# A change to a kernel

A Trainium2 kernel in Tile for eight cores. Each change is traced through the code before it is run; then its result is given, and at the end why.

## The inputs

From the reference program:

~~~python
D_MODEL = 1024
BATCH = 1
SEQ = 2048
DEPTH = 1
MEM_LEN = 256
ATT_WIDTH = D_MODEL // 2
HEAD_DIM = 64
N_ATT_HEADS = ATT_WIDTH // HEAD_DIM
CONV_WIDTH = D_MODEL - ATT_WIDTH
CONV_K = 3
DILATED_PATTERNS = ((128, 1), (512, 4), (2048, 16))
N_MEM_HEADS = 4
MEM_HEAD_DIM = D_MODEL // N_MEM_HEADS
D_FF = 4 * D_MODEL
NORM_EPS = 1e-6
NEG_INF = -1e30
IN_COLS = 3 * ATT_WIDTH + 3 * CONV_WIDTH
kernel_name = "hybrid_dilated_attn_shortconv_block"
_drawn_inputs = setup_float32
def setup_float32(seed: int = 0) -> dict:
    key = jax.random.key(0)
    ks = jax.random.split(key, 17)
    f32 = jnp.float32
    def dense(k, fan_in, shape, gain=1.0):
        return jax.random.normal(k, shape, f32) * (gain * fan_in ** -0.5)
    def gain(k, n):
        return 1.0 + 0.02 * jax.random.normal(k, (n,), f32)
    return {
        "x": jax.random.normal(ks[0], (BATCH, SEQ, D_MODEL), f32),
        "mem": jax.random.normal(ks[1], (BATCH, MEM_LEN, D_MODEL), f32),
        "g_mix": gain(ks[2], D_MODEL),
        "w_in": dense(ks[3], D_MODEL, (D_MODEL, IN_COLS)),
        "conv_w": dense(ks[4], CONV_K, (CONV_K, CONV_WIDTH)),
        "g_attn_out": gain(ks[5], ATT_WIDTH),
        "g_conv_out": gain(ks[6], CONV_WIDTH),
        "w_out": dense(ks[7], D_MODEL, (D_MODEL, D_MODEL), 0.5),
        "g_xattn": gain(ks[8], D_MODEL),
        "g_mem": gain(ks[9], D_MODEL),
        "w_q_mem": dense(ks[10], D_MODEL, (D_MODEL, D_MODEL)),
        "w_kv_mem": dense(ks[11], D_MODEL, (D_MODEL, 2 * D_MODEL)),
        "w_o_mem": dense(ks[12], D_MODEL, (D_MODEL, D_MODEL), 0.5),
        "g_mlp": gain(ks[13], D_MODEL),
        "w_up": dense(ks[14], D_MODEL, (D_MODEL, D_FF)),
        "w_down": dense(ks[15], D_FF, (D_FF, D_MODEL), 0.5),
        "g_final": gain(ks[16], D_MODEL),
    }
def setup_float32(seed=0):
    import zlib
    import numpy as np
    out = dict(_drawn_inputs(seed))
    spreads = {}
    factors = {'g_mix': 3.424,
     'g_attn_out': 8.0,
     'g_conv_out': 8.0,
     'g_xattn': 8.0,
     'g_mem': 8.0,
     'g_mlp': 4.941,
     'g_final': 2.866}
    for name, (base, spread) in spreads.items():
        noise = np.random.default_rng([zlib.crc32(name.encode()), seed]).standard_normal(out[name].shape)
        drawn = base * np.exp(spread * noise) if base else spread * noise
        out[name] = __import__('jax').numpy.asarray(drawn.astype(out[name].dtype))
    for name, factor in factors.items():
        out[name] = (out[name] * factor).astype(out[name].dtype)
    return out
def setup_inputs():
    return {k: jnp.asarray(v).astype(jnp.bfloat16) for k, v in setup_float32(0).items()}
~~~

## The kernel

This version passes the check below. Parts that the changes do not touch are left out, as marked.

~~~python
import concourse.bass as bass
from concourse import mybir
from concourse.libnrt import PhysicalAddress
from concourse.replica_groups import get_dma_mask_from_physical, logical_to_physical_core_id
bf = mybir.dt.bfloat16
f32 = mybir.dt.float32
hf = mybir.dt.float16
PRE = 1.0 / 16
LN16 = 2.772588722239781
LN8 = 2.0794415416798357
A = mybir.ActivationFunctionType
Op = mybir.AluOpType
AX = mybir.AxisListType
CORES = ("core_a", "core_b", "hbm")
GROUPS = [list(range(8))]
EPS = 1e-6
NEG = -1e30
BIG = 3e38
KB = 1024
def to_root(tc, cc, sem, gall, t, src):
    for arm in tc.SwitchCoreId([mybir.EngineType.Pool], n=256):
        rank = arm.logical % 8
# ... lines 23 to 33 left out
        if rank == 0:
            cc.wait_inc(sem, total, acquire=[gall[:, t]])
def input_shard_spec():
    return {"x": (None, CORES, None), "w_kv_mem": (None, CORES)}
def kernel(tc, ins, outs):
    nc = tc.nc
    V, S, G, T = nc.vector, nc.scalar, nc.gpsimd, nc.tensor
    with (
# ... lines 42 to 47 left out
        tc.tile_pool(name="dr", bufs=1, space=bass.MemoryType.DRAM) as dr,
    ):
        def mmt(shape=(128, 512), dt=f32):
            return pm.tile(list(shape), dt, name="mm", tag="mm")
        def att(shape=(128, 512), dt=f32):
            return pa.tile(list(shape), dt, name="oo", tag="oo")
        def cvt(shape=(128, 512), dt=f32):
            return pc.tile(list(shape), dt, name="cv", tag="cv")
        def gate(dma, inst):
            tc.add_manual_dep(dma.ins, inst.ins.name,
                              mybir.DependencyInfo(mybir.DependencyClass.Sync, mybir.DependencyReason.DATA),
                              reason="pace")
        S.preload_act_table_set("natural_log_exp_and_others")
        xn = [el.tile([128, 1024], bf, name=f"xn{t}", offset=t * 2 * KB) for t in range(2)]
        gmx = sb.tile([8, 128], bf, name="gmx")
        gst = sb.tile([40, 128], bf, name="gst")
        ga = sb.tile([128, 4], bf, name="ga")
        nc.sync.dma_start(out=gmx[:], in_=ins["g_mix"].rearrange("(a b) -> a b", b=128))
        for t in range(2):
            nc.sync.dma_start(out=xn[t][:], in_=ins["x"][0, t * 128:(t + 1) * 128, :])
        def load_win(g, deps=(None, None)):
            w = wp.tile([128, 8, 512], bf, name=f"win{g}", offset=g * 8 * KB)
            for h in range(2):
                d = nc.sync.dma_start(out=w[:, h * 4:(h + 1) * 4, :],
                                      in_=ins["w_in"].rearrange("(k p) n -> p k n", p=128)[:, h * 4:(h + 1) * 4, g * 512:(g + 1) * 512])
                if deps[h] is not None:
                    gate(d, deps[h])
            return w
        win = [load_win(g) for g in range(3)]
        mn = [el.tile([128, 1024], bf, name=f"mn{t}", offset=(4 + t * 2) * KB) for t in range(2)]
        for t in range(2):
            nc.sync.dma_start(out=mn[t][:], in_=ins["mem"][0, t * 128:(t + 1) * 128, :])
        wkv = wp.tile([128, 8, 256], bf, name="wkv", offset=108 * KB)
# ... lines 81 to 87 left out
        ident = sb.tile([128, 128], bf, name="ident")
        G.memset(ident[:], 0.0)
        G.affine_select(out=ident[:], in_=ident[:], pattern=[[-1, 128]], compare_op=Op.not_equal,
                        fill=1.0, base=0, channel_multiplier=1)
        ones = sb.tile([128, 128], bf, name="ones")
        V.memset(ones[:], 1.0)
        wrm = sb.tile([128, 512], bf, name="wrm")
        V.memset(wrm[:], 0.0)
        epsc = sb.tile([128, 1], f32, name="epsc")
        V.memset(epsc[:], EPS)
        ln16 = sb.tile([128, 3], f32, name="ln16")
# ... lines 99 to 101 left out
        identh = sb.tile([128, 128], hf, name="identh")
# ... lines 103 to 106 left out
        mb = sb.tile([128, 256], f32, name="mb")
        G.memset(mb[:], 0.0)
        G.affine_select(out=mb[:, 0:128], in_=mb[:, 0:128], pattern=[[1, 128]],
                        compare_op=Op.is_ge, fill=NEG, base=0, channel_multiplier=-1)
        G.affine_select(out=mb[:, 128:256], in_=mb[:, 128:256], pattern=[[-1, 128]],
                        compare_op=Op.is_ge, fill=NEG, base=0, channel_multiplier=1)
        mb3 = sb.tile([128, 4, 128], bf, name="mb3")
        G.memset(mb3[:], 0.0)
        G.affine_select(out=mb3[:], in_=mb3[:], pattern=[[0, 4], [-1, 128]],
                        compare_op=Op.is_ge, fill=NEG, base=0, channel_multiplier=1)
        em = sb.tile([128, 2, 256], bf, name="em")
        G.memset(em[:], BIG)
        G.affine_select(out=em[:, :, 0:128], in_=em[:, :, 0:128], pattern=[[0, 2], [1, 128]],
                        compare_op=Op.is_ge, fill=0.0, base=0, channel_multiplier=-1)
        G.affine_select(out=em[:, :, 128:256], in_=em[:, :, 128:256], pattern=[[0, 2], [-1, 128]],
                        compare_op=Op.is_ge, fill=0.0, base=0, channel_multiplier=1)
        um = sb.tile([128, 4], bf, name="um")
        G.memset(um[:], 1.0)
        G.affine_select(out=um[:], in_=um[:], pattern=[[-32, 4]], compare_op=Op.is_ge, fill=0.0,
                        base=0, channel_multiplier=1)
        G.affine_select(out=um[:], in_=um[:], pattern=[[32, 4]], compare_op=Op.is_ge, fill=0.0,
                        base=31, channel_multiplier=-1)
        bm = sb.tile([128, 32], bf, name="bm")
        with nc.allow_low_precision("exact 0/1 sums"):
            V.tensor_reduce(out=bm[:], in_=ident[:].rearrange("p (u v) -> p v u", u=4), axis=AX.X, op=Op.add)
        hs = sb.tile([8, 128], bf, name="hs")
        G.memset(hs[:], 1.0)
        G.affine_select(out=hs[:], in_=hs[:], pattern=[[1, 128]], compare_op=Op.is_ge, fill=0.0,
                        base=0, channel_multiplier=-16)
        G.affine_select(out=hs[:], in_=hs[:], pattern=[[-1, 128]], compare_op=Op.is_ge, fill=0.0,
                        base=15, channel_multiplier=16)
        hm = sb.tile([128, 8, 2], f32, name="hm")
        V.memset(hm[:], 1.0)
        V.memset(hm[:, 0:1, :], 0.0)
        qa = wp.tile([68, 2048], hf, name="qa", offset=48 * KB)
        ka = wp.tile([68, 2048], hf, name="ka", offset=52 * KB)
        vT = wp.tile([64, 2048], hf, name="vT", offset=56 * KB)
        osr = wp.tile([65, 2048], hf, name="osr", offset=60 * KB)
        va = wp.tile([128, 3, 16, 65], hf, name="va", offset=112 * KB)
        kvall = wp.tile([128, 8, 2, 256], hf, name="kvall", offset=119 * KB)
        R4 = qa[64:68, :].rearrange("p (n u j) -> p n u j", n=4, u=4)
        dg = sb.tile([128, 4, 128], hf, name="dg")
        V.memset(dg[64:68], 1.0)
        G.affine_select(out=dg[64:68], in_=dg[64:68], pattern=[[1, 4], [0, 128]], compare_op=Op.is_equal,
                        fill=0.0, base=0, channel_multiplier=-1)
        V.memset(ka[64:68, :], 1.0)
        V.memset(va[:, :, :, 64:65], 1.0)
        gT = sb.tile([128, 48], f32, name="gT")
        tg = cvt((128, 1024), bf)
        T.transpose(tg[:, 0:8], gmx[:], ident[0:8, 0:8])
        V.tensor_scalar(gT[:, 0:8], tg[:, 0:8], PRE, None, op0=Op.mult)
        g_mix, g_xat, g_mlp, g_mem, g_cvo = (gT[:, 0:8], gT[:, 8:16], gT[:, 16:24], gT[:, 24:32], gT[:, 32:36])
        cw = gT[:, 36:48].rearrange("p (t c) -> p t c", t=3)
        def gb(g, a, b, n):
            return g[:, a:b].unsqueeze(2).to_broadcast([128, b - a, n])
        def bc(r, n):
            return r.unsqueeze(1).to_broadcast([r.shape[0], n, r.shape[1]])
        def rstd(name, sqt, nch, d, shape=256, pre=False, tag="rst"):
            ps = cvt()
            for k in range(nch):
                T.matmul(ps[:, 0:shape], ones[:], sqt[:, k, :], start=(k == 0), stop=(k == nch - 1))
            r = sb.tile([128, shape], f32, name=name, tag=tag, bufs=2 if tag == "rst" else 1)
            S.activation(r[:], ps[:, 0:shape], A.Ln, bias=epsc[:], scale=1.0 / d)
            if pre == 2:
                rq = sb.tile([128, shape], f32, name=name + "q")
                S.activation(rq[:], r[:], A.Exp, scale=-0.5, bias=ln16[:, 1:2])
                S.activation(r[:], r[:], A.Exp, scale=-0.5, bias=ln16[:, 0:1])
                return r, rq
            if pre:
                S.activation(r[:], r[:], A.Exp, scale=-0.5, bias=ln16[:, 0:1])
            else:
                S.activation(r[:], r[:], A.Exp, scale=-0.5)
            return r
        xg = sb.tile([128, 8, 258], hf, name="xg", tag="t1")
        sq = sb.tile([128, 8, 256], bf, name="sq", tag="t2")
        xT = sb.tile([128, 8, 256], bf, name="xT", tag="t4")
        for j in range(2):
            tp = mmt((128, 4, 256), bf)
            for kk in range(4):
                for t in range(2):
                    k = 4 * j + kk
                    T.transpose(tp[:, kk, t * 128:(t + 1) * 128], xn[t][:, k * 128:(k + 1) * 128], ident[:])
            V.tensor_tensor(xg[:, 4 * j:4 * j + 4, 2:258], tp[:], gb(g_mix, 4 * j, 4 * j + 4, 256), op=Op.mult)
            S.activation(sq[:, 4 * j:4 * j + 4, :], tp[:], A.Square)
            S.activation(xT[:, 4 * j:4 * j + 4, :], tp[:], A.Copy)
        r1, r1q = rstd("r1", sq, 8, 1024, pre=2, tag="r1")
        hx = sb.tile([128, 8, 2], hf, name="hx")
        V.tensor_tensor(hx[:], xg[:, :, 256:258], bc(r1[:, 254:256], 8), op=Op.mult)
        hall = sb.tile([128, 8, 8, 2], hf, name="hall")
        col1 = tc.collective(replica_groups=GROUPS, shared_outs=[hall[:], qa[:], ka[:], vT[:], kvall[:]], sems=5)
        cc = col1.__enter__()
        inc = cc.remote_dma_broadcast_einops(hall[:], hx[:], remote_sem=cc.sems[3], repeat="R p k t -> S p R k t")
        dsts, evs = [qa, ka, vT], []
        for g in range(3):
            sr = el.tile([128, 4, 256], hf, name=f"src{g}", offset=(8 + g * 2) * KB)
            ps = [mmt((128, 2, 256)) for _ in range(2)]
            for k in range(8):
                wv = win[g][:, k, :].rearrange("p (m c) -> p c m", c=4)
                for c in range(4):
                    T.matmul(ps[c // 2][:, c % 2, :], wv[:, c, :], xg[:, k, 2:258],
                             start=(k == 0 and c % 2 == 0), stop=(k == 7 and c % 2 == 1), skip_group_check=True)
            for j in range(2):
                ev = V.tensor_tensor(sr[:, 2 * j:2 * j + 2, :], ps[j][:], bc((r1q if g == 0 else r1)[:], 2), op=Op.mult)
            evs.append(ev)
            cc.remote_dma_broadcast_einops(
                dsts[g][0:64, :].rearrange("p (r t) -> p r t", r=8), sr[:],
                remote_sem=cc.sems[g], rearrange="R (S j) c t -> S (c j) R t")
        cc.wait_inc(cc.sems[3], inc, acquire=[hall[:]])
        for g in range(3):
            cc.wait_inc(cc.sems[g], inc, acquire=[dsts[g][:]])
        w_cg = load_win(4, (evs[1], None))
        w_xc = load_win(5, (evs[2], None))
        w_bg = load_win(3)
        wout = wp.tile([128, 8, 1024], bf, name="wout", offset=64 * KB)
        nc.sync.dma_start(out=wout[:, 4:8, :],
                          in_=ins["w_out"][512:1024].rearrange("(c p) n -> p c n", p=128))
        nc.sync.dma_start(out=wout[:, 0:4, :],
                          in_=ins["w_out"][0:512].rearrange("(m c) n -> m c n", c=4))
        wqm = wp.tile([128, 8, 1024], bf, name="wqm", offset=80 * KB)
        wom = wp.tile([128, 8, 1024], bf, name="wom", offset=96 * KB)
        for w, nm_ in ((wqm, "w_q_mem"), (wom, "w_o_mem")):
            for h in range(4):
                nc.sync.dma_start(out=w[:, 2 * h:2 * h + 2, :],
                                  in_=ins[nm_].rearrange("(k p) n -> p k n", p=128)[:, 2 * h:2 * h + 2, :])
        T.transpose(tg[:, 64:104], gst[:], ident[0:40, 0:40])
        V.tensor_copy(gT[:, 8:48], tg[:, 64:104])
        V.tensor_scalar(gT[:, 8:24], gT[:, 8:24], PRE, None, op0=Op.mult)
        memT = sb.tile([128, 8, 256], hf, name="memT", tag="t5")
        msq = sb.tile([128, 8, 256], bf, name="msq", tag="t2")
# ... lines 236 to 244 left out
        pkv = cvt((128, 2, 256))
        for a in range(2):
            for k in range(8):
                T.matmul(pkv[:, a, :], wkv[:, k, a * 128:(a + 1) * 128], memT[:, k, :], start=(k == 0), stop=(k == 7))
        kvs = sb.tile([128, 2, 256], hf, name="kvs")
        V.tensor_tensor(kvs[:], pkv[:], bc(rm[:], 2), op=Op.mult)
        inc = cc.remote_dma_broadcast_einops(kvall[:], kvs[:], remote_sem=cc.sems[4], repeat="R p a m -> S p R a m")
        cc.wait_inc(cc.sems[4], inc, acquire=[kvall[:]])
        col1.__exit__(None, None, None)
        q1 = qa[:].rearrange("d (n p) -> d n p", n=16)
        k1 = ka[:].rearrange("d (n p) -> d n p", n=16)
        v1 = vT[:].rearrange("d (n p) -> d n p", n=16)
# ... lines 257 to 259 left out
        q3 = qa[:].rearrange("d (p r) -> d r p", r=16)
        k3 = ka[:].rearrange("d (p r) -> d r p", r=16)
        v3 = vT[:].rearrange("d (p r) -> d r p", r=16)
        emf = em[:].rearrange("p a b -> p (a b)")
        mx3 = sb.tile([128, 16], f32, name="mx3")
# ... lines 265 to 271 left out
        nmx3 = sb.tile([128, 16], hf, name="nmx3")
        V.tensor_scalar(nmx3[:], mx3[:], -1.0, None, op0=Op.mult)
        idv = identh[:].rearrange("p (n u s) -> p n s u", n=4, s=8)
        def maxpass(n):
            mx = sb.tile([128, 8], f32, name="mx", tag="mx", bufs=2)
            jk = el.tile([128, 256], f32, name="mjk", offset=15 * KB)
            for g in range(4):
                ps = mmt((128, 2, 256))
                for i in range(2):
                    if g < 2:
                        b = 4 * n + 2 * g + i
                        q, c, p = q1[0:64, b, :], k1[0:64, b, :], k1[0:64, b - 1:b + 1, :]
                        lone = b == 0
                    else:
                        r = 2 * (g - 2) + i
                        q, c, p = q2[0:64, r, n, :], k2[0:64, r, n, :], k2[0:64, r, n - 1:n + 1, :]
                        lone = n == 0
                    if lone:
                        T.matmul(ps[:, i, 128:256], q, c, start=True, stop=True)
                        V.tensor_tensor_reduce(jk[:, 0:128], ps[:, i, 128:256], mb[:, 128:256], 1.0, NEG, Op.add, Op.max,
                                               mx[:, 2 * g + i:2 * g + i + 1])
                    else:
                        T.matmul(ps[:, i, :], q, p, start=True, stop=True)
                        V.tensor_tensor_reduce(jk[:], ps[:, i, :], mb[:], 1.0, NEG, Op.add, Op.max,
                                               mx[:, 2 * g + i:2 * g + i + 1])
            nmx = sb.tile([128, 8], hf, name="nmx", tag="nmx", bufs=2)
            V.tensor_scalar(nmx[:], mx[:], -1.0, None, op0=Op.mult)
            am = sb.tile([128, 4, 4], hf, name="am", tag="am", bufs=2)
            V.tensor_tensor(am[:], nmx[:, 4:8].unsqueeze(2).to_broadcast([128, 4, 4]),
                            um[:].unsqueeze(1).to_broadcast([128, 4, 4]), op=Op.mult)
            pt = att()
            T.matmul(pt[64:68, 0:128], nmx[:, 0:4], identh[:], start=True, stop=True)
            for r in range(4):
                T.matmul(pt[64:68, 128:256].rearrange("p (v r) -> p r v", r=4)[:, r, :], am[:, r, :], bm[:],
                         start=True, stop=True)
            for s in range(8):
                T.matmul(pt[64:68, 256 + s * 16:256 + (s + 1) * 16], idv[:, n, s, :], nmx3[:], start=True, stop=True)
            nm = sb.tile([128, 128], hf, name="nm", tag="nm", bufs=2)
            V.tensor_reduce(out=nm[64:68, :], in_=pt[64:68, 0:384].rearrange("p (a j) -> p j a", a=3), axis=AX.X, op=Op.min)
            V.tensor_tensor(R4[:, n], dg[64:68], bc(nm[64:68, :], 4), op=Op.mult)
        def exps(ps, rows, width):
            pT = el.tile([128, 512], bf, name="pT", tag="pT", bufs=8, offset=0)
            S.activation(pT[0:rows, 0:width], ps[0:rows, 0:width], A.Exp)
            return pT
        def span(n):
            oT = att()
            first = [True]
            def pv(dst, lhsT, rhs, last=False):
                T.matmul(dst, lhsT, rhs, start=first[0], stop=last, skip_group_check=True)
                first[0] = False
            b0 = 4 * n
            psA = mmt()
            for i in range(2):
                T.matmul(psA[:, i * 256:(i + 1) * 256], k1[:, b0 + i, :], q1[:, b0 + i:b0 + i + 2, :], start=True, stop=True)
            pA = exps(psA, 128, 512)
            psB = mmt()
            T.matmul(psB[:, 0:256], k1[:, b0 + 2, :], q1[:, b0 + 2:b0 + 4, :], start=True, stop=True)
            T.matmul(psB[:, 256:384], k1[:, b0 + 3, :], q1[:, b0 + 3, :], start=True, stop=True)
            wB = 384
            if n:
                wB = 512
                T.matmul(psB[:, 384:512], k1[:, b0 - 1, :], q1[:, b0, :], start=True, stop=True)
            pB = exps(psB, 128, wB)
            V.tensor_tensor(pA[:], pA[:], emf, op=Op.min)
            for i in range(2):
                pv(oT[0:65, i * 128:i * 128 + 256], va[:, 0, b0 + i, :], pA[:, i * 256:(i + 1) * 256])
            V.tensor_tensor(pB[:, 0:wB], pB[:, 0:wB], emf[:, 0:wB], op=Op.min)
            pv(oT[0:65, 256:512], va[:, 0, b0 + 2, :], pB[:, 0:256])
            pv(oT[0:65, 384:512], va[:, 0, b0 + 3, :], pB[:, 256:384])
            if n:
                pv(oT[0:65, 0:128], va[:, 0, b0 - 1, :], pB[:, 384:512])
            o2 = oT[0:65, :].rearrange("d (p r) -> d r p", r=4)
            if n == 0:
                ps = mmt()
                for r in range(4):
                    T.matmul(ps[:, r * 128:(r + 1) * 128], k2[:, r, 0, :], q2[:, r, 0, :], start=True, stop=True)
                pT = exps(ps, 128, 512)
                V.tensor_tensor(pT[:].rearrange("p (a b) -> p a b", a=4), pT[:].rearrange("p (a b) -> p a b", a=4),
                                em[:, 0:1, 0:128].to_broadcast([128, 4, 128]), op=Op.min)
                for r in range(4):
                    pv(o2[:, r, :], va[:, 1, r, :], pT[:, r * 128:(r + 1) * 128])
            else:
                for h in range(2):
                    ps = mmt()
                    for i in range(2):
                        r = 2 * h + i
                        T.matmul(ps[:, i * 256:i * 256 + 128], k2[:, r, n, :], q2[:, r, n, :], start=True, stop=True)
                        T.matmul(ps[:, i * 256 + 128:i * 256 + 256], k2[:, r, n - 1, :], q2[:, r, n, :], start=True, stop=True)
                    pT = exps(ps, 128, 512)
                    V.tensor_tensor(pT[:], pT[:], emf, op=Op.min)
                    for i in range(2):
                        r = 2 * h + i
                        pv(o2[:, r, :], va[:, 1, 4 * n + r, :], pT[:, i * 256:i * 256 + 128])
                        pv(o2[:, r, :], va[:, 1, 4 * n - 4 + r, :], pT[:, i * 256 + 128:i * 256 + 256])
            o3 = oT[0:65, :].rearrange("d (p r) -> d r p", r=16)
            rows = 32 * (n + 1)
            ps = mmt()
            for r in range(16):
                T.matmul(ps[0:rows, r * 32:(r + 1) * 32], k3[:, r, 0:rows], q3[:, r, 32 * n:32 * n + 32], start=True, stop=True)
            pT = exps(ps, rows, 512)
            G.affine_select(out=pT[0:rows].rearrange("p (r q) -> p r q", r=16), in_=pT[0:rows].rearrange("p (r q) -> p r q", r=16),
                            pattern=[[0, 16], [1, 32]], compare_op=Op.is_ge, fill=0.0, base=32 * n, channel_multiplier=-1)
            for r in range(16):
                pv(o3[:, r, :], va[0:rows, 2, r, :], pT[0:rows, r * 32:(r + 1) * 32], last=(r == 15))
            return S.activation(osr[:, n * 512:(n + 1) * 512], oT[0:65, :], A.Copy)
        maxpass(0)
        for p, vv in enumerate((v1, v2, v3)):
            tp = cvt((128, 16, 64), hf)
            for b in range(16):
                src = vv[:, b, :] if p != 1 else vv[:, b % 4, b // 4, :]
                T.transpose(tp[:, b, :], src, identh[0:64, 0:64])
            S.activation(va[:, p, :, 0:64], tp[:], A.Copy)
        for n in range(4):
            if n < 3:
                maxpass(n + 1)
            fin = span(n)
        od = el.tile([128, 4, 256], hf, name="od", offset=8 * KB)
        dn = sb.tile([8, 256], hf, name="dn")
        with tc.collective(replica_groups=GROUPS, shared_outs=[od[:], dn[:]], sems=1) as cc:
            i1 = cc.remote_dma_broadcast_einops(dn[:], osr[64:65, :], remote_sem=cc.sems[0],
                                                rearrange="R o (S t) -> S (R o) t")
            i2 = cc.remote_dma_broadcast_einops(od[:], osr[0:64, :], remote_sem=cc.sems[0],
                                                rearrange="R (c j) (S t) -> S (R j) c t", sizes=dict(c=4))
            cc.wait_inc(cc.sems[0], i1 + i2, acquire=[od[:], dn[:]])
        pid = V.partition_id()
        r2e = sb.tile([128, 258], f32, name="r2e")
# ... lines 398 to 400 left out
        merged = sb.tile([128, 8, 256], hf, name="merged", tag="t3")
        cnv = el.tile([128, 4, 256], f32, name="cnv", offset=16 * KB)
        for c in range(4):
            dgw = sb.tile([128, 3, 128], bf, name="dgw", tag="dgw", bufs=2)
            for tap in range(3):
                G.tensor_scalar(dgw[:, tap, :], ident[:], cw[:, tap, c:c + 1], None, op0=Op.mult)
            pcg = cvt()
            for k in range(8):
                T.matmul(pcg[:, 0:258], w_cg[:, k, c * 128:(c + 1) * 128], xg[:, k, :], start=(k == 0), stop=(k == 7))
            cgs = sb.tile([128, 258], f32, name="cgs", tag="cgs", bufs=1)
            V.tensor_tensor(cgs[:], pcg[:, 0:258], r2e[:], op=Op.mult)
            pxc = cvt()
            for k in range(8):
                T.matmul(pxc[:, 0:258], w_xc[:, k, c * 128:(c + 1) * 128], xg[:, k, :], start=(k == 0), stop=(k == 7))
            u = sb.tile([128, 258], hf, name="u", tag="u", bufs=1)
            V.tensor_tensor(u[:], pxc[:, 0:258], cgs[:], op=Op.mult)
            pbg = cvt()
            for k in range(8):
                T.matmul(pbg[:, 0:256], w_bg[:, k, c * 128:(c + 1) * 128], xg[:, k, 2:258], start=(k == 0), stop=(k == 7))
            for tap in range(3):
                T.matmul(pbg[:, 256:512], dgw[:, tap, :], u[:, tap:tap + 256], start=(tap == 0), stop=(tap == 2))
            bgs = sb.tile([128, 256], f32, name="bgs", tag="ct", bufs=1)
            V.tensor_tensor(bgs[:], pbg[:, 0:256], r1[:], op=Op.mult)
            V.tensor_tensor(cnv[:, c, :], pbg[:, 256:512], bgs[:], op=Op.mult)
        csq = sb.tile([128, 8, 256], bf, name="csq", tag="t2")
# ... lines 426 to 430 left out
        wup = []
        for g in range(8):
            w = wp.tile([128, 8, 512], bf, name=f"wup{g}", offset=g * 8 * KB)
            for h in range(2):
                d = nc.sync.dma_start(out=w[:, 4 * h:4 * h + 4, :],
                                  in_=ins["w_up"].rearrange("(k p) n -> p k n", p=128)[:, 4 * h:4 * h + 4, g * 512:(g + 1) * 512])
                if g == 0 and h == 0:
                    gate(d, fin)
            wup.append(w)
        wdn = []
        for g in range(8):
            w = wp.tile([128, 4, 1024], bf, name=f"wdn{g}", offset=(64 + g * 8) * KB)
# ... lines 443 to 446 left out
        gfb = sb.tile([128, 1024], bf, name="gfb")
        nc.scalar.dma_start(out=gfb[:], in_=ins["g_final"][:].partition_broadcast(128))
        rd = sb.tile([8, 256], f32, name="rd")
        V.reciprocal(rd[:], dn[:])
        rh = sb.tile([8, 2, 256], hf, name="rh")
# ... lines 452 to 456 left out
        at_ = el.tile([128, 4, 256], hf, name="at_", offset=10 * KB)
        V.tensor_tensor(at_[:], od[:], bc(prd[:, 0:256], 4), op=Op.mult)
        asq = sb.tile([128, 8, 256], bf, name="asq", tag="t2")
        S.activation(asq[:, 0:4, :], at_[:], A.Square)
        ra = rstd("ra", asq, 4, 512)
        gaf = sb.tile([128, 4], f32, name="gaf")
# ... lines 463 to 470 left out
        xr = sb.tile([128, 8, 256], f32, name="xr")
        x2g = sb.tile([128, 8, 258], hf, name="x2g", tag="t1")
        sq2 = sb.tile([128, 8, 256], bf, name="sq2", tag="t2")
# ... lines 474 to 483 left out
        vm = el.tile([128, 2, 4, 2, 128], hf, name="vm", offset=16 * KB)
# ... lines 485 to 490 left out
        qm = sb.tile([128, 8, 256], hf, name="qm", tag="t5")
        omT = sb.tile([128, 8, 256], hf, name="omT", tag="t3")
        for h in range(4):
# ... lines 494 to 503 left out
            mxm = sb.tile([128, 2], f32, name="mxm", tag="mxm", bufs=2)
            V.tensor_reduce(out=mxm[:], in_=pss[:], axis=AX.X, op=Op.max)
            V.tensor_scalar(mxm[:], mxm[:], -1.0 / 16, None, op0=Op.mult)
            P = el.tile([128, 2, 256], hf, name="P", tag="P", bufs=2, offset=12 * KB)
            sm = sb.tile([128, 2], f32, name="sm", tag="sm", bufs=2)
# ... lines 509 to 516 left out
            pTm = el.tile([128, 2, 256], hf, name="pTm", tag="pTm", bufs=2, offset=14 * KB)
# ... lines 518 to 528 left out
        x3g = sb.tile([128, 8, 258], hf, name="x3g", tag="t1")
        x3b = sb.tile([128, 8, 256], bf, name="x3b", tag="t4")
# ... lines 531 to 538 left out
        aT = el.tile([128, 32, 256], bf, name="aT", offset=0)
        for i in range(16):
# ... lines 541 to 546 left out
            rl = el.tile([128, 2, 256], f32, name="rl", tag="rl", bufs=2, offset=16 * KB)
# ... lines 548 to 550 left out
        x3nt = sb.tile([128, 2, 1024], bf, name="x3nt", tag="t3")
        obt = sb.tile([128, 2, 1024], bf, name="obt", tag="t5")
        for t in range(2):
# ... lines 554 to 558 left out
            s3 = sb.tile([128, 1], f32, name=f"s3{t}")
            jk = sb.tile([128, 1024], bf, name="jk", tag="t2")
# ... lines 561 to 566 left out
        gall = wp.tile([128, 2, 8, 1024], bf, name="gall", offset=0)
# ... lines 568 to 570 left out
        cc = col3.__enter__()
        for t in range(2):
# ... lines 573 to 577 left out
            x4 = sb.tile([128, 1024], f32, name="x4", tag="t1", bufs=1)
            s4 = sb.tile([128, 2], f32, name="s4", tag="s4", bufs=2)
            for h in range(2):
                V.scalar_tensor_tensor(x4[:, h * 512:(h + 1) * 512], py[h][:], r3q[t][:], x3n[t][:, h * 512:(h + 1) * 512],
                                       op0=Op.mult, op1=Op.add)
                jk = sb.tile([128, 1024], bf, name="jk", tag="t2")
                S.activation(jk[:, 0:512], x4[:, h * 512:(h + 1) * 512], A.Square, accum_out=s4[:, h:h + 1])
            rf = sb.tile([128, 1], f32, name="rf", tag="rf", bufs=2)
# ... lines 586 to 594 left out
~~~

## The check

Each version is built for the chip and then run in the instruction-level simulator with its race detector on. The run must end, and the outputs must be finite and agree with the reference within bounds. A version can fail by a data race, a semaphore race, a deadlock, NaN or inf, wrong values, a read of memory that it has not written, or a refusal by the build. The simulator fills memory that was never written with NaN and refuses most reads of bytes that still belong to an earlier tile. Tile gives a tile its slot at its first write; tiles of one tag take their slots in the order in which the code first writes them, while other ready work may be reordered; a deadlock over slots is found when the kernel is built.

## Change 1, to the kernel above

~~~diff
--- before.py
+++ after.py
@@ -62,9 +62,9 @@
         gmx = sb.tile([8, 128], bf, name="gmx")
         gst = sb.tile([40, 128], bf, name="gst")
         ga = sb.tile([128, 4], bf, name="ga")
+        nc.sync.dma_start(out=xn[0][:], in_=ins["x"][0, 0:128, :])
+        nc.scalar.dma_start(out=xn[1][:], in_=ins["x"][0, 128:256, :])
         nc.sync.dma_start(out=gmx[:], in_=ins["g_mix"].rearrange("(a b) -> a b", b=128))
-        for t in range(2):
-            nc.sync.dma_start(out=xn[t][:], in_=ins["x"][0, t * 128:(t + 1) * 128, :])
         def load_win(g, deps=(None, None)):
             w = wp.tile([128, 8, 512], bf, name=f"win{g}", offset=g * 8 * KB)
             for h in range(2):
@@ -143,7 +143,7 @@
         vT = wp.tile([64, 2048], hf, name="vT", offset=56 * KB)
         osr = wp.tile([65, 2048], hf, name="osr", offset=60 * KB)
         va = wp.tile([128, 3, 16, 65], hf, name="va", offset=112 * KB)
-        kvall = wp.tile([128, 8, 2, 256], hf, name="kvall", offset=119 * KB)
+        kvall = wp.tile([128, 8, 2, 256], hf, name="kvall", offset=118 * KB + 256)
         R4 = qa[64:68, :].rearrange("p (n u j) -> p n u j", n=4, u=4)
         dg = sb.tile([128, 4, 128], hf, name="dg")
         V.memset(dg[64:68], 1.0)
@@ -152,7 +152,7 @@
         V.memset(ka[64:68, :], 1.0)
         V.memset(va[:, :, :, 64:65], 1.0)
         gT = sb.tile([128, 48], f32, name="gT")
-        tg = cvt((128, 1024), bf)
+        tg = mmt((128, 1024), bf)
         T.transpose(tg[:, 0:8], gmx[:], ident[0:8, 0:8])
         V.tensor_scalar(gT[:, 0:8], tg[:, 0:8], PRE, None, op0=Op.mult)
         g_mix, g_xat, g_mlp, g_mem, g_cvo = (gT[:, 0:8], gT[:, 8:16], gT[:, 16:24], gT[:, 24:32], gT[:, 32:36])
@@ -180,56 +180,52 @@
         xg = sb.tile([128, 8, 258], hf, name="xg", tag="t1")
         sq = sb.tile([128, 8, 256], bf, name="sq", tag="t2")
         xT = sb.tile([128, 8, 256], bf, name="xT", tag="t4")
-        for j in range(2):
-            tp = mmt((128, 4, 256), bf)
-            for kk in range(4):
+        tps = [cvt((128, 2, 256), bf), att((128, 2, 256), bf), cvt((128, 2, 256), bf), att((128, 2, 256), bf)]
+        for j in range(4):
+            for kk in range(2):
                 for t in range(2):
-                    k = 4 * j + kk
-                    T.transpose(tp[:, kk, t * 128:(t + 1) * 128], xn[t][:, k * 128:(k + 1) * 128], ident[:])
-            V.tensor_tensor(xg[:, 4 * j:4 * j + 4, 2:258], tp[:], gb(g_mix, 4 * j, 4 * j + 4, 256), op=Op.mult)
-            S.activation(sq[:, 4 * j:4 * j + 4, :], tp[:], A.Square)
-            S.activation(xT[:, 4 * j:4 * j + 4, :], tp[:], A.Copy)
+                    k = 2 * j + kk
+                    T.transpose(tps[j][:, kk, t * 128:(t + 1) * 128], xn[t][:, k * 128:(k + 1) * 128], ident[:])
+            if j < 2:
+                V.tensor_tensor(xg[:, 2 * j:2 * j + 2, 2:258], tps[j][:], gb(g_mix, 2 * j, 2 * j + 2, 256), op=Op.mult)
+            else:
+                for kk in range(2):
+                    k = 2 * j + kk
+                    S.activation(xg[:, k, 2:258], tps[j][:, kk, :], A.Copy, scale=g_mix[:, k:k + 1])
+        for j in range(4):
+            S.activation(sq[:, 2 * j:2 * j + 2, :], tps[j][:], A.Square)
+            V.tensor_copy(xT[:, 2 * j:2 * j + 2, :], tps[j][:])
         r1, r1q = rstd("r1", sq, 8, 1024, pre=2, tag="r1")
         hx = sb.tile([128, 8, 2], hf, name="hx")
         V.tensor_tensor(hx[:], xg[:, :, 256:258], bc(r1[:, 254:256], 8), op=Op.mult)
         hall = sb.tile([128, 8, 8, 2], hf, name="hall")
-        col1 = tc.collective(replica_groups=GROUPS, shared_outs=[hall[:], qa[:], ka[:], vT[:], kvall[:]], sems=5)
+        od = wp.tile([128, 4, 256], hf, name="od", offset=126 * KB + 256)
+        dn = sb.tile([8, 256], hf, name="dn")
+        col1 = tc.collective(replica_groups=GROUPS, shared_outs=[hall[:], qa[:], ka[:], vT[:], kvall[:], od[:], dn[:]], sems=6)
         cc = col1.__enter__()
         inc = cc.remote_dma_broadcast_einops(hall[:], hx[:], remote_sem=cc.sems[3], repeat="R p k t -> S p R k t")
-        dsts, evs = [qa, ka, vT], []
+        dsts, pace = [qa, ka, vT], {}
         for g in range(3):
             sr = el.tile([128, 4, 256], hf, name=f"src{g}", offset=(8 + g * 2) * KB)
             ps = [mmt((128, 2, 256)) for _ in range(2)]
             for k in range(8):
                 wv = win[g][:, k, :].rearrange("p (m c) -> p c m", c=4)
                 for c in range(4):
-                    T.matmul(ps[c // 2][:, c % 2, :], wv[:, c, :], xg[:, k, 2:258],
+                    pace[g, k] = T.matmul(ps[c // 2][:, c % 2, :], wv[:, c, :], xg[:, k, 2:258],
                              start=(k == 0 and c % 2 == 0), stop=(k == 7 and c % 2 == 1), skip_group_check=True)
             for j in range(2):
-                ev = V.tensor_tensor(sr[:, 2 * j:2 * j + 2, :], ps[j][:], bc((r1q if g == 0 else r1)[:], 2), op=Op.mult)
-            evs.append(ev)
+                V.tensor_tensor(sr[:, 2 * j:2 * j + 2, :], ps[j][:], bc((r1q if g == 0 else r1)[:], 2), op=Op.mult)
             cc.remote_dma_broadcast_einops(
                 dsts[g][0:64, :].rearrange("p (r t) -> p r t", r=8), sr[:],
                 remote_sem=cc.sems[g], rearrange="R (S j) c t -> S (c j) R t")
         cc.wait_inc(cc.sems[3], inc, acquire=[hall[:]])
         for g in range(3):
             cc.wait_inc(cc.sems[g], inc, acquire=[dsts[g][:]])
-        w_cg = load_win(4, (evs[1], None))
-        w_xc = load_win(5, (evs[2], None))
-        w_bg = load_win(3)
-        wout = wp.tile([128, 8, 1024], bf, name="wout", offset=64 * KB)
-        nc.sync.dma_start(out=wout[:, 4:8, :],
-                          in_=ins["w_out"][512:1024].rearrange("(c p) n -> p c n", p=128))
-        nc.sync.dma_start(out=wout[:, 0:4, :],
-                          in_=ins["w_out"][0:512].rearrange("(m c) n -> m c n", c=4))
-        wqm = wp.tile([128, 8, 1024], bf, name="wqm", offset=80 * KB)
-        wom = wp.tile([128, 8, 1024], bf, name="wom", offset=96 * KB)
-        for w, nm_ in ((wqm, "w_q_mem"), (wom, "w_o_mem")):
-            for h in range(4):
-                nc.sync.dma_start(out=w[:, 2 * h:2 * h + 2, :],
-                                  in_=ins[nm_].rearrange("(k p) n -> p k n", p=128)[:, 2 * h:2 * h + 2, :])
-        T.transpose(tg[:, 64:104], gst[:], ident[0:40, 0:40])
-        V.tensor_copy(gT[:, 8:48], tg[:, 64:104])
+        w_cg = load_win(4, (pace[1, 3], pace[1, 5]))
+        w_xc = load_win(5, (pace[2, 2], pace[2, 4]))
+        tg2 = att((128, 1024), bf)
+        T.transpose(tg2[:, 0:40], gst[:], ident[0:40, 0:40])
+        V.tensor_copy(gT[:, 8:48], tg2[:, 0:40])
         V.tensor_scalar(gT[:, 8:24], gT[:, 8:24], PRE, None, op0=Op.mult)
         memT = sb.tile([128, 8, 256], hf, name="memT", tag="t5")
         msq = sb.tile([128, 8, 256], bf, name="msq", tag="t2")
@@ -245,12 +241,23 @@
         pkv = cvt((128, 2, 256))
         for a in range(2):
             for k in range(8):
-                T.matmul(pkv[:, a, :], wkv[:, k, a * 128:(a + 1) * 128], memT[:, k, :], start=(k == 0), stop=(k == 7))
+                pace["m", a, k] = T.matmul(pkv[:, a, :], wkv[:, k, a * 128:(a + 1) * 128], memT[:, k, :], start=(k == 0), stop=(k == 7))
         kvs = sb.tile([128, 2, 256], hf, name="kvs")
         V.tensor_tensor(kvs[:], pkv[:], bc(rm[:], 2), op=Op.mult)
         inc = cc.remote_dma_broadcast_einops(kvall[:], kvs[:], remote_sem=cc.sems[4], repeat="R p a m -> S p R a m")
         cc.wait_inc(cc.sems[4], inc, acquire=[kvall[:]])
-        col1.__exit__(None, None, None)
+        w_bg = load_win(3, (pace["m", 0, 0], pace["m", 0, 0]))
+        wout = wp.tile([128, 8, 1024], bf, name="wout", offset=64 * KB)
+        gate(nc.sync.dma_start(out=wout[:, 4:8, :],
+                               in_=ins["w_out"][512:1024].rearrange("(c p) n -> p c n", p=128)), pace["m", 1, 7])
+        gate(nc.sync.dma_start(out=wout[:, 0:4, :],
+                               in_=ins["w_out"][0:512].rearrange("(m c) n -> m c n", c=4)), pace["m", 1, 7])
+        wqm = wp.tile([128, 8, 1024], bf, name="wqm", offset=80 * KB)
+        wom = wp.tile([128, 8, 1024], bf, name="wom", offset=96 * KB)
+        for w, nm_ in ((wqm, "w_q_mem"), (wom, "w_o_mem")):
+            for h in range(4):
+                gate(nc.sync.dma_start(out=w[:, 2 * h:2 * h + 2, :],
+                                       in_=ins[nm_].rearrange("(k p) n -> p k n", p=128)[:, 2 * h:2 * h + 2, :]), pace["m", 1, 7])
         q1 = qa[:].rearrange("d (n p) -> d n p", n=16)
         k1 = ka[:].rearrange("d (n p) -> d n p", n=16)
         v1 = vT[:].rearrange("d (n p) -> d n p", n=16)
@@ -272,6 +279,7 @@
         nmx3 = sb.tile([128, 16], hf, name="nmx3")
         V.tensor_scalar(nmx3[:], mx3[:], -1.0, None, op0=Op.mult)
         idv = identh[:].rearrange("p (n u s) -> p n s u", n=4, s=8)
+        o12 = wp.tile([65, 2048], f32, name="o12", offset=0)
         def maxpass(n):
             mx = sb.tile([128, 8], f32, name="mx", tag="mx", bufs=2)
             jk = el.tile([128, 256], f32, name="mjk", offset=15 * KB)
@@ -286,14 +294,11 @@
                         r = 2 * (g - 2) + i
                         q, c, p = q2[0:64, r, n, :], k2[0:64, r, n, :], k2[0:64, r, n - 1:n + 1, :]
                         lone = n == 0
-                    if lone:
-                        T.matmul(ps[:, i, 128:256], q, c, start=True, stop=True)
-                        V.tensor_tensor_reduce(jk[:, 0:128], ps[:, i, 128:256], mb[:, 128:256], 1.0, NEG, Op.add, Op.max,
-                                               mx[:, 2 * g + i:2 * g + i + 1])
-                    else:
-                        T.matmul(ps[:, i, :], q, p, start=True, stop=True)
-                        V.tensor_tensor_reduce(jk[:], ps[:, i, :], mb[:], 1.0, NEG, Op.add, Op.max,
-                                               mx[:, 2 * g + i:2 * g + i + 1])
+                    lo = 128 if lone else 0
+                    T.matmul(ps[:, i, lo:256], q, c if lone else p, start=True, stop=True)
+                    V.tensor_tensor_reduce(jk[:, lo:256], ps[:, i, lo:256], mb[:, lo:256], 1.0, NEG, Op.add, Op.max,
+                                           mx[:, 2 * g + i:2 * g + i + 1])
+                yield
             nmx = sb.tile([128, 8], hf, name="nmx", tag="nmx", bufs=2)
             V.tensor_scalar(nmx[:], mx[:], -1.0, None, op0=Op.mult)
             am = sb.tile([128, 4, 4], hf, name="am", tag="am", bufs=2)
@@ -304,14 +309,15 @@
             for r in range(4):
                 T.matmul(pt[64:68, 128:256].rearrange("p (v r) -> p r v", r=4)[:, r, :], am[:, r, :], bm[:],
                          start=True, stop=True)
-            for s in range(8):
-                T.matmul(pt[64:68, 256 + s * 16:256 + (s + 1) * 16], idv[:, n, s, :], nmx3[:], start=True, stop=True)
+            for e in range(8):
+                T.matmul(pt[64:68, 256 + e * 16:256 + (e + 1) * 16], idv[:, n, e, :], nmx3[:], start=True, stop=True)
             nm = sb.tile([128, 128], hf, name="nm", tag="nm", bufs=2)
             V.tensor_reduce(out=nm[64:68, :], in_=pt[64:68, 0:384].rearrange("p (a j) -> p j a", a=3), axis=AX.X, op=Op.min)
             V.tensor_tensor(R4[:, n], dg[64:68], bc(nm[64:68, :], 4), op=Op.mult)
-        def exps(ps, rows, width):
+            yield
+        def exps(ps, width):
             pT = el.tile([128, 512], bf, name="pT", tag="pT", bufs=8, offset=0)
-            S.activation(pT[0:rows, 0:width], ps[0:rows, 0:width], A.Exp)
+            S.activation(pT[:, 0:width], ps[:, 0:width], A.Exp)
             return pT
         def span(n):
             oT = att()
@@ -323,7 +329,9 @@
             psA = mmt()
             for i in range(2):
                 T.matmul(psA[:, i * 256:(i + 1) * 256], k1[:, b0 + i, :], q1[:, b0 + i:b0 + i + 2, :], start=True, stop=True)
-            pA = exps(psA, 128, 512)
+            pA = exps(psA, 512)
+            V.tensor_tensor(pA[:], pA[:], emf, op=Op.min)
+            yield
             psB = mmt()
             T.matmul(psB[:, 0:256], k1[:, b0 + 2, :], q1[:, b0 + 2:b0 + 4, :], start=True, stop=True)
             T.matmul(psB[:, 256:384], k1[:, b0 + 3, :], q1[:, b0 + 3, :], start=True, stop=True)
@@ -331,25 +339,28 @@
             if n:
                 wB = 512
                 T.matmul(psB[:, 384:512], k1[:, b0 - 1, :], q1[:, b0, :], start=True, stop=True)
-            pB = exps(psB, 128, wB)
-            V.tensor_tensor(pA[:], pA[:], emf, op=Op.min)
+            pB = exps(psB, wB)
+            V.tensor_tensor(pB[:, 0:wB], pB[:, 0:wB], emf[:, 0:wB], op=Op.min)
             for i in range(2):
                 pv(oT[0:65, i * 128:i * 128 + 256], va[:, 0, b0 + i, :], pA[:, i * 256:(i + 1) * 256])
-            V.tensor_tensor(pB[:, 0:wB], pB[:, 0:wB], emf[:, 0:wB], op=Op.min)
-            pv(oT[0:65, 256:512], va[:, 0, b0 + 2, :], pB[:, 0:256])
-            pv(oT[0:65, 384:512], va[:, 0, b0 + 3, :], pB[:, 256:384])
-            if n:
-                pv(oT[0:65, 0:128], va[:, 0, b0 - 1, :], pB[:, 384:512])
+            yield
             o2 = oT[0:65, :].rearrange("d (p r) -> d r p", r=4)
+            def pvB():
+                pv(oT[0:65, 256:512], va[:, 0, b0 + 2, :], pB[:, 0:256])
+                pv(oT[0:65, 384:512], va[:, 0, b0 + 3, :], pB[:, 256:384])
+                if n:
+                    pv(oT[0:65, 0:128], va[:, 0, b0 - 1, :], pB[:, 384:512])
             if n == 0:
                 ps = mmt()
                 for r in range(4):
                     T.matmul(ps[:, r * 128:(r + 1) * 128], k2[:, r, 0, :], q2[:, r, 0, :], start=True, stop=True)
-                pT = exps(ps, 128, 512)
+                pT = exps(ps, 512)
                 V.tensor_tensor(pT[:].rearrange("p (a b) -> p a b", a=4), pT[:].rearrange("p (a b) -> p a b", a=4),
                                 em[:, 0:1, 0:128].to_broadcast([128, 4, 128]), op=Op.min)
+                pvB()
+                yield
                 for r in range(4):
-                    pv(o2[:, r, :], va[:, 1, r, :], pT[:, r * 128:(r + 1) * 128])
+                    pv(o2[:, r, :], va[:, 1, r, :], pT[:, r * 128:(r + 1) * 128], last=(r == 3))
             else:
                 for h in range(2):
                     ps = mmt()
@@ -357,42 +368,57 @@
                         r = 2 * h + i
                         T.matmul(ps[:, i * 256:i * 256 + 128], k2[:, r, n, :], q2[:, r, n, :], start=True, stop=True)
                         T.matmul(ps[:, i * 256 + 128:i * 256 + 256], k2[:, r, n - 1, :], q2[:, r, n, :], start=True, stop=True)
-                    pT = exps(ps, 128, 512)
+                    pT = exps(ps, 512)
                     V.tensor_tensor(pT[:], pT[:], emf, op=Op.min)
+                    if h == 0:
+                        pvB()
+                    yield
                     for i in range(2):
                         r = 2 * h + i
                         pv(o2[:, r, :], va[:, 1, 4 * n + r, :], pT[:, i * 256:i * 256 + 128])
-                        pv(o2[:, r, :], va[:, 1, 4 * n - 4 + r, :], pT[:, i * 256 + 128:i * 256 + 256])
-            o3 = oT[0:65, :].rearrange("d (p r) -> d r p", r=16)
-            rows = 32 * (n + 1)
+                        pv(o2[:, r, :], va[:, 1, 4 * n - 4 + r, :], pT[:, i * 256 + 128:i * 256 + 256], last=(r == 3))
+            S.activation(o12[:, n * 512:(n + 1) * 512], oT[0:65, :], A.Copy)
+        def wide(t):
             ps = mmt()
-            for r in range(16):
-                T.matmul(ps[0:rows, r * 32:(r + 1) * 32], k3[:, r, 0:rows], q3[:, r, 32 * n:32 * n + 32], start=True, stop=True)
-            pT = exps(ps, rows, 512)
-            G.affine_select(out=pT[0:rows].rearrange("p (r q) -> p r q", r=16), in_=pT[0:rows].rearrange("p (r q) -> p r q", r=16),
-                            pattern=[[0, 16], [1, 32]], compare_op=Op.is_ge, fill=0.0, base=32 * n, channel_multiplier=-1)
-            for r in range(16):
-                pv(o3[:, r, :], va[0:rows, 2, r, :], pT[0:rows, r * 32:(r + 1) * 32], last=(r == 15))
-            return S.activation(osr[:, n * 512:(n + 1) * 512], oT[0:65, :], A.Copy)
-        maxpass(0)
+            for i in range(4):
+                r = 4 * t + i
+                T.matmul(ps[:, i * 128:(i + 1) * 128], k3[:, r, :], q3[:, r, :], start=True, stop=True)
+            pT = exps(ps, 512)
+            eng = G if t % 2 else V
+            if t % 2:
+                G.affine_select(out=pT[:].rearrange("p (r q) -> p r q", r=4), in_=pT[:].rearrange("p (r q) -> p r q", r=4),
+                                pattern=[[0, 4], [1, 128]], compare_op=Op.is_ge, fill=0.0, base=0, channel_multiplier=-1)
+            else:
+                V.tensor_tensor(pT[:].rearrange("p (a b) -> p a b", a=4), pT[:].rearrange("p (a b) -> p a b", a=4),
+                                em[:, 0:1, 0:128].to_broadcast([128, 4, 128]), op=Op.min)
+            yield
+            o3 = att((128, 4, 128))
+            for i in range(4):
+                T.matmul(o3[0:65, i, :], va[:, 2, 4 * t + i, :], pT[:, i * 128:(i + 1) * 128], start=True, stop=True)
+            V.tensor_tensor(osr[:].rearrange("d (p r) -> d r p", r=16)[:, 4 * t:4 * t + 4, :], o3[0:65],
+                            o12[:].rearrange("d (p r) -> d r p", r=16)[:, 4 * t:4 * t + 4, :], op=Op.add)
+        def mix(*gens):
+            gens = list(gens)
+            while gens:
+                for g in list(gens):
+                    if next(g, 1) == 1:
+                        gens.remove(g)
+        mix(maxpass(0))
         for p, vv in enumerate((v1, v2, v3)):
             tp = cvt((128, 16, 64), hf)
             for b in range(16):
                 src = vv[:, b, :] if p != 1 else vv[:, b % 4, b // 4, :]
                 T.transpose(tp[:, b, :], src, identh[0:64, 0:64])
             S.activation(va[:, p, :, 0:64], tp[:], A.Copy)
-        for n in range(4):
-            if n < 3:
-                maxpass(n + 1)
-            fin = span(n)
-        od = el.tile([128, 4, 256], hf, name="od", offset=8 * KB)
-        dn = sb.tile([8, 256], hf, name="dn")
-        with tc.collective(replica_groups=GROUPS, shared_outs=[od[:], dn[:]], sems=1) as cc:
-            i1 = cc.remote_dma_broadcast_einops(dn[:], osr[64:65, :], remote_sem=cc.sems[0],
-                                                rearrange="R o (S t) -> S (R o) t")
-            i2 = cc.remote_dma_broadcast_einops(od[:], osr[0:64, :], remote_sem=cc.sems[0],
-                                                rearrange="R (c j) (S t) -> S (R j) c t", sizes=dict(c=4))
-            cc.wait_inc(cc.sems[0], i1 + i2, acquire=[od[:], dn[:]])
+        for n in range(3):
+            mix(maxpass(n + 1), span(n))
+        mix(span(3), wide(0), wide(1), wide(2), wide(3))
+        i1 = cc.remote_dma_broadcast_einops(dn[:], osr[64:65, :], remote_sem=cc.sems[5],
+                                            rearrange="R o (S t) -> S (R o) t")
+        i2 = cc.remote_dma_broadcast_einops(od[:], osr[0:64, :], remote_sem=cc.sems[5],
+                                            rearrange="R (c j) (S t) -> S (R j) c t", sizes=dict(c=4))
+        cc.wait_inc(cc.sems[5], i1 + i2, acquire=[od[:], dn[:]])
+        col1.__exit__(None, None, None)
         pid = V.partition_id()
         r2e = sb.tile([128, 258], f32, name="r2e")
         V.tensor_copy(xg[:, :, 0:2], hall[:, bass.ds((pid + 7) % 8, 1), :, :].rearrange("p o k t -> p (o k) t"))
@@ -400,25 +426,28 @@
         V.tensor_tensor(r2e[:, 2:258], r1[:], r1[:], op=Op.mult)
         merged = sb.tile([128, 8, 256], hf, name="merged", tag="t3")
         cnv = el.tile([128, 4, 256], f32, name="cnv", offset=16 * KB)
+        cgs = wp.tile([128, 4, 258], f32, name="cgs", offset=8 * KB)
+        u = wp.tile([128, 4, 258], hf, name="u", offset=13 * KB)
+        dgw = wp.tile([128, 4, 3, 128], bf, name="dgw", offset=16 * KB)
         for c in range(4):
-            dgw = sb.tile([128, 3, 128], bf, name="dgw", tag="dgw", bufs=2)
             for tap in range(3):
-                G.tensor_scalar(dgw[:, tap, :], ident[:], cw[:, tap, c:c + 1], None, op0=Op.mult)
+                G.tensor_scalar(dgw[:, c, tap, :], ident[:], cw[:, tap, c:c + 1], None, op0=Op.mult)
+        for c in range(4):
             pcg = cvt()
             for k in range(8):
                 T.matmul(pcg[:, 0:258], w_cg[:, k, c * 128:(c + 1) * 128], xg[:, k, :], start=(k == 0), stop=(k == 7))
-            cgs = sb.tile([128, 258], f32, name="cgs", tag="cgs", bufs=1)
-            V.tensor_tensor(cgs[:], pcg[:, 0:258], r2e[:], op=Op.mult)
+            V.tensor_tensor(cgs[:, c, :], pcg[:, 0:258], r2e[:], op=Op.mult)
+        for c in range(4):
             pxc = cvt()
             for k in range(8):
                 T.matmul(pxc[:, 0:258], w_xc[:, k, c * 128:(c + 1) * 128], xg[:, k, :], start=(k == 0), stop=(k == 7))
-            u = sb.tile([128, 258], hf, name="u", tag="u", bufs=1)
-            V.tensor_tensor(u[:], pxc[:, 0:258], cgs[:], op=Op.mult)
+            V.tensor_tensor(u[:, c, :], pxc[:, 0:258], cgs[:, c, :], op=Op.mult)
+        for c in range(4):
             pbg = cvt()
             for k in range(8):
                 T.matmul(pbg[:, 0:256], w_bg[:, k, c * 128:(c + 1) * 128], xg[:, k, 2:258], start=(k == 0), stop=(k == 7))
             for tap in range(3):
-                T.matmul(pbg[:, 256:512], dgw[:, tap, :], u[:, tap:tap + 256], start=(tap == 0), stop=(tap == 2))
+                T.matmul(pbg[:, 256:512], dgw[:, c, tap, :], u[:, c, tap:tap + 256], start=(tap == 0), stop=(tap == 2))
             bgs = sb.tile([128, 256], f32, name="bgs", tag="ct", bufs=1)
             V.tensor_tensor(bgs[:], pbg[:, 0:256], r1[:], op=Op.mult)
             V.tensor_tensor(cnv[:, c, :], pbg[:, 256:512], bgs[:], op=Op.mult)
@@ -428,14 +457,15 @@
         for c in range(4):
             V.scalar_tensor_tensor(merged[:, 4 + c, :], cnv[:, c, :], g_cvo[:, c:c + 1], rc[:],
                                    op0=Op.mult, op1=Op.mult)
+        rd = sb.tile([8, 256], f32, name="rd")
+        fin = V.reciprocal(rd[:], dn[:])
         wup = []
         for g in range(8):
             w = wp.tile([128, 8, 512], bf, name=f"wup{g}", offset=g * 8 * KB)
             for h in range(2):
                 d = nc.sync.dma_start(out=w[:, 4 * h:4 * h + 4, :],
                                   in_=ins["w_up"].rearrange("(k p) n -> p k n", p=128)[:, 4 * h:4 * h + 4, g * 512:(g + 1) * 512])
-                if g == 0 and h == 0:
-                    gate(d, fin)
+                gate(d, fin)
             wup.append(w)
         wdn = []
         for g in range(8):
@@ -446,8 +476,6 @@
             wdn.append(w)
         gfb = sb.tile([128, 1024], bf, name="gfb")
         nc.scalar.dma_start(out=gfb[:], in_=ins["g_final"][:].partition_broadcast(128))
-        rd = sb.tile([8, 256], f32, name="rd")
-        V.reciprocal(rd[:], dn[:])
         rh = sb.tile([8, 2, 256], hf, name="rh")
         V.tensor_copy(rh[:, 0, :], rd[:])
         V.tensor_tensor(rh[:, 1, :], rd[:], rh[:, 0, :], op=Op.subtract)
~~~

### Trace

1. Inventory, in diff order.
 - x loads: `xn[1]` moves to the scalar queue, and `gmx` is loaded after them.
 - `kvall` moves from 119 KB to 118 KB + 256.
 - `tg` goes from tag cv to tag mm.
 - The x transposes use four tiles `tps` (cv, oo, cv, oo); `xg` is written half by V and half by S; `xT` is written by V.
 - `od` (wp, 126 KB + 256) and `dn` join `col1`, which has 6 semaphores.
 - `pace` replaces `evs`; `tg2` is in tag oo; the weight loads w_bg, wout, wqm and wom come after the kv broadcast.
 - `o12` (wp, offset 0, f32 [65, 2048]) is new.
 - `maxpass` and `span` become generators; `wide(t)` and `mix` are new; the last exchange uses `cc.sems[5]`.
 - `cgs`, `u` and `dgw` move into wp at 8, 13 and 16 KB, with the conv loop split in four.
 - `rd` and its reciprocal move up, `fin` is now that reciprocal, and every wup load is gated on `fin`.

2. Offsets in wp.
 - `va` takes 3·16·65·2 = 6240 bytes from 114688, ending at 120928. `kvall` starts at 121088 and takes 8192, ending at 129280, which is exactly where `od` starts. `od` takes 2048 and ends at 131328.
 - The largest earlier end is wdn7 at 128 KB = 131072, so the pool reaches 256 bytes further. The pool lines and the SBUF total are left out, so the sum cannot be formed.
 - `o12` takes 8192 bytes, 0 to 8 KB, exactly over win0. `cgs` takes 4128 from 8192, ending at 12320; `u` takes 2064 from 13312, ending at 15376; `dgw` takes 3072 from 16384, ending at 19456. These lie over win1 and win2, whose last readers are the g=1 and g=2 projection matmuls. w_bg starts at 24 KB, so nothing live is hit.

3. The x prologue. Does any read lack its writer? `xg[:, :, 2:258]` is covered for k=0..3 by V (j=0,1) and for k=4..7 by S (j=2,3). `sq` and `xT` are covered for all four j. The S scale is `g_mix[:, k:k+1]`, a [128, 1] f32 operand, which the Trainium skill's ScalarE page allows. Each `tps` transpose writes 128 bf16 elements from an even start with unit step, so every pair is an aligned word. `tg` is read by `tensor_scalar` straight after its transpose, and the late use has its own `tg2`. This hunk closes.

4. Moved loads. `wom` at 96 to 112 KB lies over `wkv` at 108 to 112 KB. Its loads now follow the matmuls that read `wkv` and are gated on `pace["m", 1, 7]`, the last of them. w_cg and w_xc are gated on matmuls g=1 and g=2, which wait on neither. No cycle shows here.

5. Last exchange. `i1` and `i2` both count on `cc.sems[5]`, which no other broadcast uses; the wait is for `i1 + i2`, and `col1.__exit__` follows. `od` and `dn` are in `shared_outs`. The semaphore side closes.

6. Running `mix(maxpass(n + 1), span(n))`. A bare `yield` gives None, so `next(g, 1) == 1` is true only when a generator is exhausted; the rounds alternate properly. For n=0, `maxpass(1)` writes R4 block 1 while `span(0)` reads only block 0 of qa. Block 0 was written by `mix(maxpass(0))`. `maxpass(3)` finishes in the n=2 call, so all rows 64:68 of qa are written before any `wide`. The V, S and transpose work that fills `va` also comes before the loop. This closes.

7. Values of `wide`. Scores are k3[:, r, :] against q3[:, r, :], 128 keys by 128 queries. For t=0 and 2, V takes the minimum with `em[:, 0:1, 0:128]`; for t=1 and 3, G zeroes where query minus key is negative. The two masks agree. The output for p = 0..127 at r = 4t..4t+3 is strided over all 2048 columns (column = 16p + r).

8. Who writes `o12` before `wide` reads it? The writer is the last statement of `span`: `S.activation(o12[:, n * 512:(n + 1) * 512], oT[0:65, :], A.Copy)`. The loop `for n in range(3)` runs spans 0, 1 and 2 to the end, so columns 0:1536 are written. Columns 1536:2048 are left to `span(3)`, inside `mix(span(3), wide(0), wide(1), wide(2), wide(3))`.

9. That call by rounds.
 - Round 1: `span(3)` does psA and pA, then yields. Each `wide(t)` does scores, exp and mask, then yields.
 - Round 2: `span(3)` does psB and the first `pv` matmuls into oT, then yields. `wide(0)` resumes after its only yield, issues four o3 matmuls, then `V.tensor_tensor(osr..., o3[0:65], o12[:].rearrange("d (p r) -> d r p", r=16)[:, 0:4, :], op=Op.add)`, and is exhausted. `wide(1)`, `wide(2)` and `wide(3)` do the same.
 - Round 3: `span(3)` h=0, yield. Round 4: h=1, yield. Round 5: the last `pv`, then the copy into `o12[:, 1536:2048]`.
 So all four wide adds are traced three rounds before that copy.

10. Can scheduling put the copy first? The read takes p = 96..127, columns 16·96 + r = 1536 + r up to 2047. Tile derives dependencies from program order, so a read traced before a write becomes write-after-read: the copy must wait for the adds. No manual dependency is set on these adds. The early order is therefore enforced on every schedule.

11. What do those bytes hold? Under the name `o12`, columns 1536:2048 (bytes 6144 to 8191 of each of 65 partitions) were never written; beneath lies what win0 left. It is a read of unwritten or earlier-tile bytes, which the simulator refuses.

12. A competing failure. The copy in `span(3)` waits for the adds (step 10); the adds need o3 in tag oo; oT of `span(3)` holds an oo slot from round 2 until that copy. With one oo buffer this would be a cycle found at build. The pool's `bufs` is left out, so it is only possible. With two or more, each o3 is freed by its add, and the build goes on.

13. Later places. `cgs[:, c, :]` and `u[:, c, :]` are written for each c before the loops that read them. `fin = V.reciprocal(rd[:], dn[:])` follows the `acquire` of `dn`, and the wup gates do not feed it. wdn7 lies over `od`, but the printed reader of `od`, the `at_` multiply, has no operand from wdn. Nothing earlier is displaced.

14. Weighing. The read of `o12` columns 1536:2048 ahead of their only writer is certain from the printed lines, whatever the schedule. The oo-slot cycle and the 256-byte growth rest on unseen lines and rank below it. The forecast is a refused read of memory not written under `o12`, at the add of `wide(0)`.

Verdict before the run: it reads memory that it has not written, or goes out of bounds (chance of passing: 4 in 100).

### Result

The version read memory that it had not written, or went out of bounds.

~~~text
concourse.bass_interp.WorkerFailure: Worker process crashed during simulation: 1 (exit code 1), 2 (exit code 1), 3 (exit code 1), 4 (exit code 1), 5 (exit code 1), 6 (exit code 1), 7 (exit code 1), 8 (exit code 1)
Worker 1 raised RuntimeError: Attempt to read data for sbuf tensor o12_508 (id: 62) accessed memory that's potentially conflicting with
- win0_123 (line 69, id: 11)
(The other workers' errors are in this exception's `raised`, and on stderr.)
~~~

## Trying a fix

Steps 8 to 11 found this: `o12_508` is read by the adds in `wide`, and `win0_123` is the earlier tile still owning columns 1536:2048. The repair must trace the adds after the copy in `span(3)`; three more yields do so and keep the interleaving.

~~~diff
--- before.py
+++ after.py
@@ -392,5 +392,6 @@
                 V.tensor_tensor(pT[:].rearrange("p (a b) -> p a b", a=4), pT[:].rearrange("p (a b) -> p a b", a=4),
                                 em[:, 0:1, 0:128].to_broadcast([128, 4, 128]), op=Op.min)
-            yield
+            for _ in range(4):
+                yield
             o3 = att((128, 4, 128))
             for i in range(4):
~~~

`span(3)` yields four times and is first in `mix`, so its copy is traced in round 5 before any `wide` resumes. Four `pT` tiles of `wide` stay live beside at most four of `span(3)`, which `bufs=8` holds. Each o3 is now asked for after the last use of oT, so the slot cycle of step 12 is gone too. A later fault in the moved exchange or the pool sizes may still have been hidden. Chance of passing: 82 in 100.

The patched version passed the check.

The pass confirms that delaying the adds past the copy in `span(3)` suffices for the check; the patched version was not run on a chip. It cures the fault. "keeps the interleaving" is true of the scores, exp and masks of `wide`; its o3 matmuls and adds are now traced after the whole of `span(3)` instead of in round 2. The `pT` tiles made by `wide` and `span(3)` in that call recount to eight, though not all are live at once. The prologue and conv hunks were not tested alone.

## Why change 1 failed

The rule: Tile takes dependencies from code order, so a read traced before its only writer is never held for it. Before the change no such order existed: each `span` accumulated all three patterns into its own oT and copied that to `osr`, so no span read another span's columns.

A chip would be harmed: the code orders the copy after the adds, so the last 512 columns of `osr` would add leftover `win0` bytes (not run).

The trace in hindsight. The forecast of a refused read under `o12` was right; the message does not name which add made it. Steps 8 to 11 decided it and hold, and the message bears out the earlier tile that step 11 allowed for.

The ends of `va`, `kvall` and `od` recount to 120928, 129280 and 131328.

Step 12's cycle over tag oo rested on the unprinted `bufs`; the simulator was reached, so the build found no such cycle, nor a space refusal for step 2's 256 bytes. The patched version keeps that growth, and traces each o3 only after the copy of `span(3)`.

To carry over. When generators are interleaved by a round-robin driver, count the yields before a consumer's read and before its producer's write: under Tile the traced order becomes the dependency, so a read traced first is never held for the later write.
